# A change to a kernel

A Trainium2 kernel in raw Bass. Each change is traced through the code before it is run; then its result is given, and at the end why.

## The inputs

From the reference program:

~~~python
D_MODEL = 1024
BATCH = 1
SEQ = 256
DEPTH = 2
GRID_W = 64
CTX_LEN = 256
NORM_EPS = 1e-6
RW_HEAD_DIM = 64
RW_DIM = D_MODEL // 2
RW_HEADS = RW_DIM // RW_HEAD_DIM
RW_LORA_W = 32
RW_LORA_A = 32
RW_LORA_G = 96
RW_GN_EPS = 64e-5
RW_COLS = 3 * RW_DIM + 2 * RW_LORA_W + 2 * RW_LORA_A + RW_LORA_G
RW_SPLITS = (RW_DIM, 2 * RW_DIM, 3 * RW_DIM, 3 * RW_DIM + 2 * RW_LORA_W, 3 * RW_DIM + 2 * RW_LORA_W + 2 * RW_LORA_A)
MB_HEAD_DIM = 64
MB_DIM = D_MODEL // 2
MB_HEADS = MB_DIM // MB_HEAD_DIM
MB_GROUPS = 2
MB_STATE = 128
MB_CONV = 5
MB_CHUNK = 128
MB_XBC = MB_DIM + 2 * MB_GROUPS * MB_STATE
MB_COLS = MB_DIM + MB_XBC + 2 * MB_HEADS
MB_SPLITS = (MB_DIM, MB_DIM + MB_XBC)
MIX_IN = RW_COLS + MB_COLS
MIX_OUT = RW_DIM + MB_DIM
NA_HEAD_DIM = 64
NA_HEADS = D_MODEL // NA_HEAD_DIM
NA_KH = 8
NA_KW = 16
NA_QB = 16
NA_KB = 32
D_FF = 2816
N_EXPERTS = 8
TOP_K = 2
CONV_WIDTH = 3
D_CONV = 512
N_DIFF_HEADS = 4
DIFF_QK_DIM = 64
DIFF_V_DIM = 128
N_FOURIER_GROUPS = 8
def setup_inputs(seed=0):
    out = dict(first_inputs(seed))
    for name, value in second_inputs(seed + 1).items():
        if name != "x":
            out[name + "_2"] = value
    return out
def setup_inputs(seed=0):
    import zlib
    import numpy as np
    out = dict(_drawn_inputs(seed))
    spreads = {}
    factors = {'rw_w_up': 5.039,
     'rw_k_k': 2.896,
     'rw_k_a': 2.956,
     'rw_gn_w': 5.097,
     'rw_gn_b': 19.76,
     'mb_conv_b': 4.258,
     'mb_d': 4.603,
     'mb_norm_w': 2.811,
     'na_rpb': 27.257,
     'moe_router_b': 17.977,
     'ctx_2': 3.707,
     'ada_b_2': 5.807,
     'lambda_qk_2': 8.0,
     'subln_g_2': 8.0}
    for name, (base, spread) in spreads.items():
        noise = np.random.default_rng([zlib.crc32(name.encode()), seed]).standard_normal(out[name].shape)
        drawn = base * np.exp(spread * noise) if base else spread * noise
        out[name] = jnp.asarray(drawn.astype(out[name].dtype))
    for name, factor in factors.items():
        out[name] = (out[name] * factor).astype(out[name].dtype)
    return out
~~~

## The kernel

This version passes the check below. Parts that the changes do not touch are left out, as marked.

~~~python
import math
from contextlib import ExitStack
import numpy as np
import concourse.bass as bass
from concourse import mybir
F32 = mybir.dt.float32
ALU = mybir.AluOpType
ACT = mybir.ActivationFunctionType
AX = mybir.AxisListType
P = 128
D = 1024
KT = D // P
TC = 256
TL = 256
T = TC + TL
NCH = T // P
CTX, LAT = slice(0, TC), slice(TC, T)
# ... lines 18 to 29 left out
NE = 8
# ... lines 31 to 34 left out
CAP, GROUPS_OF = 96, 3
EXTRA = 5
MRING, MCOLS, PART = 14, 1408, 352
DOWN = [(p, c) for p in range(2) for c in range(PART // 32)]
# ... lines 39 to 43 left out
ADA = 24
# ... lines 45 to 69 left out
CONSTS = [("ident", 128), ("mean", 128), ("head", 128), ("upper", 128), ("upper_in", 128),
# ... lines 71 to 73 left out
          ("first", 64), ("ones", 128), ("count", 128), ("heads", 128), ("one", 64)]
# ... lines 75 to 82 left out
def constants():
# ... lines 84 to 90 left out
    c["one"] = np.broadcast_to(np.arange(64) == 31, (P, 64))
# ... lines 92 to 130 left out
def plan_slots(w):
    slots, first = [], {}
    def add(name, source, k0, kt, cols):
        first[name] = len(slots)
        for n0, width in cols:
            src = source[k0:k0 + kt * P, n0:n0 + width].rearrange("(k p) n -> p k n", p=P)
            slots.append((kt, width, src))
    def by(start, n, width=256):
        return [(start + n0, min(width, n - n0)) for n0 in range(0, n, width)]
# ... lines 140 to 166 left out
class Counts:
# ... lines 168 to 171 left out
    def did(self, engine, *names):
        self.count[engine] = self.count.get(engine, 0) + 1
        for name in names:
            assert (engine, name) not in self.values, (engine, name)
            self.values[engine, name] = self.count[engine]
        return 1
    def at(self, engine, name):
        return 1 if self.known is None else self.known[engine, name]
    def now(self, engine):
        return self.count[engine]
# ... lines 182 to 186 left out
def build(nc, w, out, counts, stop="end"):
    did, at, now = counts.did, counts.at, counts.now
    PE, AC, VE = "tensor", "scalar", "vector"
    PEM, ACM, VEM = "tensor, experts", "scalar, experts", "vector, experts"
    slots, first = plan_slots(w)
    with ExitStack() as ctx:
# ... lines 193 to 197 left out
        def cut(t, start, *dims):
            n = int(np.prod(dims))
            ap = t[:, start:start + n]
            if len(dims) == 2:
                ap = ap.rearrange("p (a b) -> p a b", a=dims[0])
            if len(dims) == 3:
                ap = ap.rearrange("p (a b c) -> p a b c", a=dims[0], b=dims[1])
            if len(dims) == 4:
                ap = ap.rearrange("p (a b c d) -> p a b c d", a=dims[0], b=dims[1], c=dims[2])
            return ap
# ... lines 208 to 216 left out
        arena = sb("arena", 15872)
        bank = [ctx.enter_context(nc.psum_tensor(f"bank{b}", [P, 512], F32))[:, :] for b in range(8)]
# ... lines 219 to 232 left out
        pe_done, act_done, vec_done = sem("pe_done"), sem("act_done"), sem("vec_done")
        pe_moe, ac_moe, ve_moe = sem("pe_moe"), sem("ac_moe"), sem("ve_moe")
# ... lines 235 to 238 left out
        block_info = ctx.enter_context(nc.sbuf_tensor("block_info", [1, 16], mybir.dt.int32))[:, :]
# ... lines 240 to 248 left out
        ADA_COLS = 2048
# ... lines 250 to 304 left out
        bm = [take(m, 4, P) for m in ("w0", "v", "ring 1")]
        zt = take("v", 4, P)
        POWER_BANK, GROW_BANK = (7, 2), (3, 4)
        def half_of(t, i, p, half):
            return cut(t[i][:, p, :], 256 * half, 2, P)
        xs, us = take("mix", 2, P), take("mix", 2, P)
        stt_ = take("mix", 2, P)
        state = take("mix", 8, P)
        G = cut(arena, 0, FT, T)
        sg = [tmpA, tmpB]
        chunk = [cut(arena, FT * T + 1024 * i, 4, 256) for i in range(CHUNKS)]
        sums = [cut(mix_t, 512 * ((i + 4) % SUMS), 2, 256) for i in range(SUMS)]
        later_rows = arena[:, 15360:15872]
        ROWS_BANK, TURNED_BANK = 6, 7
        q1 = cut(arena, 0, KT, TL)
        k1 = cut(mix_t, 0, KT, T)
        v1 = cut(arena, 2048, NCH, D)
        rb = cut(arena, 6144, 16, 6 * GRID_W)
        prt = [arena[:, 12288 + T * i:12288 + T * i + T] for i in range(7)] + [tmpA]
        pr = [prt[0:2], prt[2:4]]
        pt = [[cut(t, 0, NCH, P) for t in prt[i:i + 2]] for i in (4, 6)]
# ... lines 326 to 332 stand in the diff
        pm, pgw = cut(arena, 6720, 2, CAP), cut(arena, 6912, GROUPS_OF, 2, P)
        sgm = [cut(arena, 7680 + PART * i, PART) for i in range(2)]
        atok = cut(arena, 8384, 2, D)
        m_slots = [ring_t[:, MCOLS * i:MCOLS * i + MCOLS] for i in range(12)]
        m_slots += [arena[:, 13056 + MCOLS * i:13056 + MCOLS * i + MCOLS] for i in range(2)]
        UP_BANKS = ((0, 1, 2, 3, 4, 5), (6, 7, 0, 1, 2, 3))
        Y_BANKS = (6, 7, 5)
        lg, gates, ge, rank, chosen = (cut(small, 16 * i, 2, NE) for i in range(5))
        cmp_, cm2 = cut(small, 80, 2, NE, NE), cut(small, 208, 2, NE, NE)
        mx, sm = small[:, 336:338], small[:, 338:340]
        place = cut(small, 340, 2, NE)
        over, order = small[:, 356:372], small[:, 372:388]
        posb, gateb = cut(small, 388, 2, 14), cut(small, 416, 2, 14)
        which, w_pick, info = cut(small, 444, EXTRA, 16), cut(small, 524, EXTRA, 16), small[:, 604:620]
        place_past = cut(small, 620, 2, 2, NE)
        gb = cut(arena, 0, 4, TL)
        gc = cut(arena, 1024, 4, TL)
        vp = cut(arena, 2048, 4, TL + 2)
        q2, k2 = cut(arena, 3080, 4, TL), cut(arena, 4104, 4, T)
        v2 = cut(arena, 6152, NCH, 512)
        p2 = cut(arena, 8200, 2, 2, T)
# ... lines 354 to 368 left out
        CENTRED = {st: hT if st == 13 else aT for st in (5, 6, 7, 8, 9, 10, 11, 12, 13)}
# ... lines 370 to 373 left out
        def _(sy):
# ... lines 375 to 381 left out
            def ada_pair_in(u):
# ... lines 383 to 386 left out
                k, n0 = 2 * (u % 4), ADA_COLS * (1 + u // 4)
                sy.dma_start(ada_pair, ada_src[:, k:k + 2, n0:n0 + ADA_COLS]).then_inc(ada_more, 16)
# ... lines 389 to 395 left out
            def chunk_in(i):
# ... lines 397 to 400 left out
                src = w[("w_ada", "ada_w_2")[b]][layer].rearrange("(k p) n -> p k n", p=P)
                n0 = 256 * (n % ADA)
                sy.dma_start(chunk[i % CHUNKS], src[:, 4 * half:4 * half + 4, n0:n0 + 256]
# ... lines 404 to 412 left out
            while s < len(slots):
# ... lines 414 to 443 left out
                    chunks_in += 1
                while (0 < chunks_in < 2 * len(GROUP_OF) and
                       GROUP_OF[(chunks_in - CHUNKS) // 2] - 1 <= tile_of(s - RING)):
                    chunk_in(chunks_in)
                    chunks_in += 1
                if s == first["qkv"] + RING:
                    sy.wait_ge(pe_done, at(PE, ("ffn out", KT - 1)))
                    sy.wait_ge(vec_done, at(VE, ("chunk", 2 * len(GROUP_OF) - 1)))
                    sy.dma_start(rb.rearrange("p h n -> p (h n)"), w["bias"]).then_inc(bias_in, 16)
                if s == first["moe"]:
                    for old in range(s - RING, s):
                        sy.wait_ge(pe_done, at(PE, ("slot", old)))
                    per = at(PEM, ("per", "moe"))
                    def taken(i):
                        return ("up", i // 16, i % 16 // 2) if i < 32 else ("down", i - 32)
                    def block_in(e, expert):
                        one = bass.ds(expert, 1)
                        for i in range(ITEMS):
                            prev = i - MRING if i >= MRING else i + MRING * (uses(i) - 1)
                            sy.wait_ge(pe_moe, e * per + (at(PEM, taken(prev)) - (per if i < MRING else 0)))
# ... lines 464 to 478 stand in the diff
                    sy.wait_ge(vec_done, at(VE, "blocks"))
                    blocks = sy.value_load(block_info[0:1, 13:14], min_val=NE, max_val=NE + EXTRA)
                    with sy.Fori(NE - 1, blocks) as e:
                        expert = sy.value_load(block_info[0:1, bass.ds(e, 1)], min_val=0,
                                               max_val=NE - 1)
                        block_in(e, expert)
                    sy.wait_ge(pe_moe, blocks * per + per)
                load(s)
                if s == first["qkv"] + 11:
                    sy.wait_ge(vec_done, at(VE, ("norm", 2, KT - 1)))
                    sy.dma_start(hT[:, :, CTX], w["ctx2T"].rearrange("(k p) n -> p k n", p=P)
                                 ).then_inc(ctx2_in, 16)
                s += 1
            sy.wait_ge(act_done, at(AC, ("norm", 12, KT - 1, 1)))
            sy.dma_start(out.rearrange("(k p) n -> p k n", p=P), hT[:, :, LAT]).then_inc(stored, 16)
            sy.wait_ge(stored, 16)
        @block.tensor
        def _(pe):
            mm = nc.tensor.matmul
            def full(s):
# ... lines 499 to 537 left out
            def ada_tiles(k, ws, first_k, last_k):
                for t in range(4):
                    i = mm(bank[7][32 * t:32 * t + 2, :], csil[:, 0, k, :], ws[:, 512 * t:512 * t + 512],
                           start=first_k, stop=last_k, skip_group_check=True)
                return i
            def ada_turned(r):
                pe.wait_ge(act_done, at(AC, ("ada rows", r)))
                pick = ident[0:98, :].rearrange("p (t c) -> p t c", c=32)[:, :, 0:2]
                for q in range(4):
                    i = mm(bank[6][:, 8 * q:8 * q + 8], ada_rows[:, q * P:q * P + P], pick,
                           start=True, stop=True, skip_group_check=True)
# ... lines 549 to 566 left out
            for half in range(2):
                s = first["zg"] + half
                ws = full(s)
                for c in range(NCH):
                    for k in range(KT):
                        if half == 0 and c == 0:
                            normed(0, k)
                        i = mm(bank[2 + c][:, half * 256:half * 256 + 256], aT[:, k, c * P:c * P + P],
                               ws[:, k, :], start=(k == 0), stop=(k == KT - 1),
                               skip_group_check=True)
# ... lines 577 to 579 left out
            for c in range(NCH):
                for k in range(KT):
                    i = mm(bank[6][:, 16 * c:16 * c + 16], aT[:, k, c * P:c * P + P], ws[:, k, :],
                           start=(k == 0), stop=(k == KT - 1), skip_group_check=True)
# ... lines 584 to 586 left out
            def turned(name, src, b, sources=4):
                for m in range(sources):
                    i = nc.tensor.transpose(bank[b][:, m * P:m * P + P], src(m), ident)
                i.then_inc(pe_done, did(PE, name))
            def rkv_tile(n):
                s, m = first["rkv"] + n // 2, 96 if RKV[n] == 13 else P
                ws = full(s)
                for k in range(KT):
                    i = mm(bank[RKV_BANK[n]][0:m, :], ws[:, k, n % 2 * P:n % 2 * P + m], aT[:, k, :],
                           start=(k == 0), stop=(k == KT - 1), skip_group_check=True)
# ... lines 597 to 606 left out
            for g in range(2):
                for c in range(NCH):
                    cs_ = slice(c * P, c * P + P)
                    i = mm(bank[g][:, c * P:c * P + P], xb[:, 4 + g, cs_], xb[:, 6 + g, cs_],
                           start=True, stop=True, skip_group_check=True)
# ... lines 612 to 614 left out
            for c in range(NCH):
                for d in range(2):
                    i = mm(bank[6][:, 16 * c + 8 * d:16 * c + 8 * d + 8],
                           const("upper_in" if d == 0 else "lower_in"), a_tok[:, c, d, :],
                           start=True, stop=True, skip_group_check=True)
            i.then_inc(pe_done, did(PE, "cs"))
            u = 0
            for d in range(2):
                for step in range(NCH):
# ... lines 624 to 630 left out
                    for h in range(8):
                        i = mm(bank[h // 4][:, (h % 4) * P:(h % 4) * P + P],
                               a_tok[:, c, d, h:h + 1].broadcast_to([P, P]),
                               const("upper_in" if d == 0 else "lower_in"),
                               start=True, stop=True, skip_group_check=True)
# ... lines 636 to 641 left out
                    if u == 6:
                        pe.wait_ge(vec_done, at(VE, ("mods", 1)))
                        pe.wait_ge(act_done, at(AC, ("kk sq", 3)))
                        for j in range(4):
                            i = mm(bank[6][32 * j:32 * j + 32, :], const("head")[:, 48:80], kk_sq[j],
                                   start=True, stop=True, skip_group_check=True)
# ... lines 648 to 650 left out
                    if step:
                        for g in range(2):
                            i = mm(bank[3][:, 256 * g:256 * g + 256], xb[:, 6 + g, cs_],
                                   st_m[:, 256 * g:256 * g + 256], start=True, stop=True,
                                   skip_group_check=True)
                        i.then_inc(pe_done, did(PE, ("y off", u)))
                    pe.wait_ge(vec_done, at(VE, ("mt", u)))
                    for h in range(8):
                        i = mm(bank[2][:, h * HD:h * HD + HD], mt[:, h, :],
                               xdt[:, c, h * HD:h * HD + HD], start=True, stop=True,
                               skip_group_check=True)
                    i.then_inc(pe_done, did(PE, ("y diag", u)))
                    pe.wait_ge(vec_done, at(VE, ("xd2", u)))
                    for g in range(2):
                        i = mm(bank[4][:, 256 * g:256 * g + 256], bt[:, c, g * P:g * P + P],
                               xd2[:, 256 * g:256 * g + 256], start=True, stop=True,
                               skip_group_check=True)
# ... lines 668 to 740 left out
            def grams(u):
                pe.wait_ge(act_done, at(AC, ("bkt", u)))
                for jj in range(2):
                    for banks, src in (((6, 1), bh), ((0, 5), kh)):
                        for q in range(2):
                            hp = slice(64 * q, 64 * q + 64)
                            i = mm(bank[banks[q]][:, 256 * jj:256 * jj + 256], src[hp, jj, :],
                                   ar[u % 2][hp, jj, :], start=True, stop=True, skip_group_check=True)
                i.then_inc(pe_done, did(PE, ("grams", u)))
            def grams_a(u):
                pe.wait_ge(vec_done, at(VE, ("bb", u, 1)))
                for jj in range(2):
                    for q in range(2):
                        hp = slice(64 * q, 64 * q + 64)
                        i = mm(bank[(6, 1)[q]][:, P * jj:P * jj + P], ar[u % 2][hp, jj, 0:P],
                               bh[hp, jj, :], start=True, stop=True, skip_group_check=True)
                i.then_inc(pe_done, did(PE, ("A", u)))
            def two(b, o, lhs, rhs):
                for m in range(2):
                    i = mm(bank[b][:, o + P * m:o + P * m + P], lhs[:, m, :], rhs[:, m, :],
                           start=True, stop=True, skip_group_check=True)
# ... lines 762 to 795 left out
            for u, (d, c, pg) in enumerate(UNITS):
# ... lines 797 to 824 left out
                for jj in range(2):
                    mm(bank[0][:, P * jj:P * jj + P], ar[u % 2][:, jj, 0:P],
                       sin_[u % 2][:, jj, :], start=True, stop=False,
                       skip_group_check=True)
                    for q in range(2):
                        h = 4 * pg + 2 * jj + q
                        i = mm(bank[0][:, P * jj + HD * q:P * jj + HD * q + HD],
                               kb[u % 2][:, 2 * q + jj, 0:P],
                               vt[:, c, h * HD:h * HD + HD],
                               start=False, stop=True, skip_group_check=True)
# ... lines 835 to 847 left out
                for jj in range(2):
                    mm(bank[5][:, P * jj:P * jj + P], ar[u % 2][:, jj, P:2 * P],
                       sin_[u % 2][:, jj, :], start=(jj == 0), stop=False, skip_group_check=True)
                    for q in range(2):
                        h = 4 * pg + 2 * jj + q
                        mm(bank[5][:, P * jj + HD * q:P * jj + HD * q + HD],
                           kb[u % 2][:, 2 * q + jj, P:2 * P], vt[:, c, h * HD:h * HD + HD],
                           start=False, stop=False, skip_group_check=True)
# ... lines 856 to 858 left out
                for jj in range(2):
                    for q in range(2):
                        i = mm(bank[0][:, P * jj + HD * q:P * jj + HD * q + HD],
                               half_of(TD, 0, q, 1)[:, jj, :], xs[:, jj, HD * q:HD * q + HD],
                               start=True, stop=True, skip_group_check=True)
# ... lines 864 to 867 left out
                for jj in range(2):
                    j = 2 * pg + jj
                    mm(bank[6][:, P * jj:P * jj + P], bkt[u % 2][:, jj, :], us[:, jj, :],
                       start=True, stop=False, skip_group_check=True)
                    i = mm(bank[6][:, P * jj:P * jj + P], bkt[u % 2][:, 2 + jj, :],
                           vt[:, c, j * P:j * P + P], start=False, stop=True,
                           skip_group_check=True)
                i.then_inc(pe_done, did(PE, ("s", u)))
                for jj in range(2):
                    for q in range(2):
                        i = mm(bank[5][:, P * jj + HD * q:P * jj + HD * q + HD],
                               bb[u % 2][:, 2 * q + jj, P:2 * P], us[:, jj, HD * q:HD * q + HD],
                               start=False, stop=True, skip_group_check=True)
                i.then_inc(pe_done, did(PE, ("y", u)))
            def mix_part(j, ks):
                sl = first["mix_out"] + j // 2
                ws = full(sl)
                for k in ks:
                    src = mix[:, k, :] if k < 4 else ym_t[:, k - 4, :]
                    if j == 0 and k < 4:
                        pe.wait_ge(vec_done, at(VE, "o_rw" if k == 3 else ("o_rw", k)))
                    i = mm(bank[MIX_BANKS[j % 5]], ws[:, k, j % 2 * P:j % 2 * P + P], src,
                           start=(k == 4), stop=(k == 3), skip_group_check=True)
# ... lines 891 to 907 left out
            def sum_up(g):
                for q in QUADS_OF[g]:
# ... lines 910 to 912 left out
                    for t in range(4):
                        n = 4 * q + t
                        pe.wait_ge(vec_done, at(VE, ("chunk", 2 * n + 1)))
                        i = mm(bank[ROWS_BANK][32 * t:32 * t + 32, :], const("one", 64)[:, 31 - m:63 - m],
                               sums[n % SUMS].rearrange("p s n -> p (s n)"), start=(m == 0), stop=(m == 5),
                               skip_group_check=True)
# ... lines 919 to 996 left out
            def values(u):
# ... lines 998 to 1000 left out
                for q in range(2):
                    pe.wait_ge(act_done, at(AC, ("pt1", u, q)))
                    hd, o = 2 * j + q, 128 * (u % 2) + 64 * q
                    for m in range(NCH):
                        i = mm(bank[6][:, o:o + HD], pt[u % 2][q][:, m, :], v1[:, m, hd * HD:hd * HD + HD],
                               start=(m == 0), stop=(m == NCH - 1), skip_group_check=True)
# ... lines 1007 to 1043 left out
            for c in range(2):
                for k in range(KT):
                    if c == 0:
                        normed(3, k)
                    i = mm(bank[1][:, 8 * c:8 * c + 8], aT[:, k, TC + c * P:TC + c * P + P],
                           ws[:, k, :], start=(k == 0), stop=(k == KT - 1), skip_group_check=True)
            i.then_inc(pe_done, did(PE, "router"))
            for n in range(4):
                c, f0 = n // 2, 4 * (n % 2)
                for m in range(4):
                    i = nc.tensor.transpose(bank[2 + n][:, m * P:m * P + P],
                                            aT[:, f0 + m, TC + c * P:TC + c * P + P], ident)
                i.then_inc(pe_done, did(PE, ("atok", n)))
            pe.wait_ge(vec_done, at(VE, "chosen"))
            mm(bank[6][:, 0:8], const("upper"), chosen[:, 0, :], start=True, stop=True,
               skip_group_check=True)
            mm(bank[6][:, 8:16], const("upper"), chosen[:, 1, :], start=True, stop=False,
               skip_group_check=True)
            mm(bank[6][:, 8:16], const("ones"), chosen[:, 0, :], start=False, stop=True,
               skip_group_check=True)
            for c in range(2):
                i = mm(bank[6][:, 16:24], const("ones"), chosen[:, c, :], start=(c == 0),
                       stop=(c == 1), skip_group_check=True)
# ... lines 1067 to 1077 stand in the diff
                    for g in range(GROUPS_OF):
                        for q in range(4):
                            tq = slice(32 * q, 32 * q + 32)
                            i = mm(bank[q][:, 256 * half:256 * half + 256], yp[tq, g, P * half:P * half + P],
                                   pgt[tq, g, :], start=(g == 0), stop=(g == GROUPS_OF - 1),
                                   skip_group_check=True)
                return i
            pe.wait_ge(vec_done, at(VE, "P first"))
            pe.wait_ge(act_done, at(AC, ("atok", 3)))
            gather().then_inc(pe_done, did(PE, "gather first"))
            def expert_block(e, mark):
                def of_act(name):
                    pe.wait_ge(ac_moe, e * aper + at(ACM, name))
                def of_act_last(name):
# ... lines 1092 to 1097 stand in the diff
                for p in range(2):
                    for k in range(KT):
# ... lines 1100 to 1106 stand in the diff
                                of_vec(("hid", 0, g - 1))
# ... lines 1108 to 1114 stand in the diff
                                i.then_inc(pe_moe, mark(PEM, ("gu", p, g), *([("up", p, k)] if g == 2 else [])))
                        if k < KT - 1:
                            i.then_inc(pe_moe, mark(PEM, ("up", p, k)))
                for n, (p, c) in enumerate(DOWN):
                    ws = landed(32 + n)
                    for g in range(GROUPS_OF):
                        if n == 0 and g == 0:
                            of_vec(("gT", 0, 2))
                            of_vec(("hid", 1, 0))
                        if c == 0 and p == 1:
                            of_vec(("gT", 1, g))
                        for q in range(4):
                            i = mm(bank[Y_BANKS[g]][32 * q:32 * q + 32, 0:256],
                                   gT[:, p, g, 32 * c:32 * c + 32],
                                   ws[:, 256 * q:256 * q + 256], start=(n == 0),
                                   stop=(n == len(DOWN) - 1), skip_group_check=True)
                    i.then_inc(pe_moe, mark(PEM, ("down", n)))
                    if n == 7:
                        of_vec(("hid", 1, 2))
                        of_act_last(("y", 2))
                        outputs_back().then_inc(pe_moe, mark(PEM, "back"))
                    if n == 14:
                        of_vec(("h", KT - 1))
                        of_vec("Pg")
                        for g in range(GROUPS_OF):
                            for c in range(2):
                                i = nc.tensor.transpose(bank[1 + g // 2][:, 256 * (g % 2) + c * P:
                                                                         256 * (g % 2) + c * P + P],
                                                        pgw[:, g, c, :], ident)
                        i.then_inc(pe_moe, mark(PEM, "gates turned"))
                    if n == 16:
                        of_vec("P")
                        gather().then_inc(pe_moe, mark(PEM, "gather"))
            def marked(engine, *names):
                return 1
            for e in range(NE - 1):
                expert_block(e, marked)
            pe.wait_ge(vec_done, at(VE, "blocks"))
            blocks = pe.value_load(block_info[0:1, 13:14], min_val=NE, max_val=NE + EXTRA)
            with pe.Fori(NE - 1, blocks) as e:
# ... lines 1155 to 1160 stand in the diff
            squares_in(5, LAT)
            product("in2", first["in2"], 8, aT, LAT, [2, 3],
                    lambda j: pe.wait_ge(act_done, at(AC, ("in2", j))), of=5)
            pe.wait_ge(act_done, at(AC, ("in2", 15)))
            pe.wait_ge(act_done, at(AC, ("norm", 13, KT - 1, 0)))
            def turn(n):
                src = q2[:, n, :] if n < 4 else k2[:, n - 4, LAT]
                if n >= 2:
                    pe.wait_ge(vec_done, at(VE, ("rope", n - 2)))
                if n >= 4:
                    pe.wait_ge(act_done, at(AC, ("k2", n - 4)))
                mm(bank[6 + n % 2][:, 0:TL], const("turn"), src, start=True, stop=True
                   ).then_inc(pe_done, did(PE, ("turn", n)))
            for half in range(2):
                s = first["in2"] + 8 + half
                ws = full(s)
                for t in range(2):
                    j = 2 * half + t
                    if j >= 2:
                        pe.wait_ge(act_done, at(AC, ("k2", j - 2)))
                    for k in range(KT):
# ... lines 1182 to 1215 left out
            def values2(w_):
# ... lines 1217 to 1221 left out
                for m in range(NCH):
                    i = mm(bank[6 + w_ % 2][:, o:o + P], pt2[:, w_ % 2, m, :], v2[:, m, hd * P:hd * P + P],
                           start=(m == 0), stop=(m == NCH - 1), skip_group_check=True)
# ... lines 1225 to 1273 left out
            for c in range(2):
                for g in range(0, KT, 2):
                    if n >= 2:
                        pe.wait_ge(act_done, at(AC, ("fab", n - 2)))
                    for m in range(2):
                        if c == 0:
                            normed(9, g + m)
                        i = mm(bank[2 + n % 2][:, 256 * m:256 * m + 256],
                               aT[:, g + m, TC + c * P:TC + c * P + P], const("cs128", 256),
                               start=True, stop=True, skip_group_check=True)
# ... lines 1284 to 1299 left out
        def _(ac):
            act = nc.scalar.activation
            def square(st, sl, k):
                src = CENTRED[st] if st in CENTRED else hT
                act(SQUARES[st][:, k, sl], src[:, k, sl], ACT.Square
# ... lines 1305 to 1324 left out
            def apply(st, sl):
                for k in range(KT):
                    ac.wait_ge(vec_done, at(VE, ("norm", st, k)))
                    for s in range(2):
# ... lines 1329 to 1339 left out
                        src = hT if st == 13 else aT
                        act(dst[:, k, SEQS[s]], src[:, k, SEQS[s]], ACT.Identity, bias=bias,
                            scale=scale).then_inc(act_done, did(AC, ("norm", st, k, s)))
            def copy(name, dst, src, scale=1.0):
                act(dst, src, ACT.Copy, scale=scale).then_inc(act_done, did(AC, name))
# ... lines 1345 to 1368 left out
            ac.wait_ge(act_done, now(AC))
            act(flat, flat, ACT.Exp, scale=-1.0).then_inc(act_done, did(AC, "exp abs"))
            ac.wait_ge(act_done, now(AC))
            act(flat, flat, ACT.Ln, bias=1.0).then_inc(act_done, did(AC, "ln"))
            act(a_neg, row("mb_a_log", 16), ACT.Exp).then_inc(act_done, did(AC, "a_neg"))
            def own(n):
                ac.wait_ge(pe_done, at(PE, ("rkv", n)))
                j = RKV[n]
                if j == 13:
                    act(llg[0:96, :], bank[RKV_BANK[n]][0:96, :], ACT.Copy, scale=mu0g[0:96, :]
                        ).then_inc(act_done, did(AC, ("own", n)))
                else:
                    dst = llw if j == 12 else (r_, k_, v_)[j // 4][:, j % 4, :]
                    act(dst, bank[RKV_BANK[n]], ACT.Copy, scale=mu0[:, j:j + 1]
# ... lines 1383 to 1429 left out
            for j in range(4):
                ac.wait_ge(pe_done, at(PE, ("ym turned", j)))
                act(ym_t[:, j, :], bank[LATE_BANKS[0][j]], ACT.Copy, scale=col("mb_norm_w", j)
# ... lines 1433 to 1536 left out
            weights(0)
            for u in range(len(NA_UNITS)):
                if u + 1 < len(NA_UNITS):
                    weights(u + 1)
                for q in range(2):
                    ac.wait_ge(pe_done, at(PE, ("pt1", u, q)))
                    copy(("pt1", u, q), pt[u % 2][q], cut(bank[4 + q], 0, NCH, P))
            for k in range(KT):
                ac.wait_ge(vec_done, at(VE, ("centre", 13, k)))
                square(13, CTX, k)
            for k in range(KT):
                if k == 4:
                    root(13, CTX)
                ac.wait_ge(vec_done, at(VE, ("na res", k)))
                square(3, LAT, k)
            norm(3, LAT)
            ac.wait_ge(vec_done, at(VE, "lg max"))
            act(small[:, 32:48], small[:, 32:48], ACT.Exp).then_inc(act_done, did(AC, "ge"))
            for n in range(4):
                ac.wait_ge(pe_done, at(PE, ("atok", n)))
                copy(("atok", n), atok[:, n // 2, 512 * (n % 2):512 * (n % 2) + 512], bank[2 + n])
# ... lines 1558 to 1569 stand in the diff
            act(small[:, 700:701], small[:, 604:605], ACT.Copy).then_inc(ac_moe, per)
            blocks = ac.value_load(block_info[0:1, 13:14], min_val=NE, max_val=NE + EXTRA)
            with ac.Fori(0, blocks) as e:
                def of_pe(name):
                    ac.wait_ge(pe_moe, e * pper + at(PEM, name))
                for p in range(2):
                    for g in range(GROUPS_OF):
                        n = GROUPS_OF * p + g
                        of_pe(("gu", p, g))
                        if n >= 2:
                            ac.wait_ge(ve_moe, e * vper + at(VEM, ("hid", (n - 2) // 3, (n - 2) % 3)))
                        act(sgm[n % 2], bank[UP_BANKS[p][2 * g]][:, 0:PART], ACT.Silu
                            ).then_inc(ac_moe, did(ACM, ("sg", p, g)))
# ... lines 1583 to 1590 stand in the diff
            counts.values[ACM, ("per", "moe")] = counts.count[ACM] - per
            squares_after(4, LAT, "moe res")
            norm(4, LAT)
            centred_squares(5, LAT)
            norm(5, LAT)
            for j in range(16):
                ac.wait_ge(pe_done, at(PE, ("in2", j)))
                src = bank[2 + j % 2][:, 0:TL]
                if j < 8:
                    copy(("in2", j), (gb if j < 4 else gc)[:, j % 4, :], src)
                elif j < 12:
                    copy(("in2", j), vp[:, j - 8, 1:TL + 1], src)
                else:
                    copy(("in2", j), q2[:, j - 12, :], src, HD ** -0.5)
            for j in range(4):
                ac.wait_ge(pe_done, at(PE, ("k2", j)))
                copy(("k2", j), k2[:, j, :], bank[2 + j % 2])
            for n in range(8):
                ac.wait_ge(pe_done, at(PE, ("v2", n)))
                copy(("v2", n), v2[:, n % 4, 256 * (n // 4):256 * (n // 4) + 256],
                     bank[4 + n % 2][:, 0:256])
# ... lines 1612 to 1657 left out
        def _(ve):
# ... lines 1659 to 1673 left out
            def scaled(st, sl):
# ... lines 1675 to 1677 left out
                ve.wait_ge(vec_done, now(VE))
                src = CENTRED[st] if st in CENTRED else hT
                dst = hT if st == 13 else aT
                for k in range(KT):
                    V.tensor_tensor(dst[:, k, sl], src[:, k, sl], tmpA[:, 0:n], ALU.mult
# ... lines 1683 to 1688 left out
            def op(name, ins):
                ins.then_inc(vec_done, did(VE, name))
                ve.wait_ge(vec_done, now(VE))
            def residual(name, j, src, gate, seqs):
                for s in seqs:
                    part = src[:, SEQS[s]] if len(seqs) == 2 else src
# ... lines 1695 to 1707 left out
            def scales(stages):
                ve.wait_ge(vec_done, now(VE))
# ... lines 1710 to 1721 left out
            def products_by_partition(ns):
                for n in ns:
                    b = LATER[n // ADA][0]
                    for k in range(KT):
# ... lines 1726 to 1728 left out
                        for s in range(2 if k else 0):
# ... lines 1730 to 1732 left out
                            else:
                                ve.wait_ge(vec_done, now(VE) - 1)
# ... lines 1735 to 1737 left out
            def columns_out(g):
# ... lines 1739 to 1743 left out
                for c in range(4):
                    s_, half = c // 2, c % 2
                    src = cut(bank[TURNED_BANK], c * P, 4, 32)[:, :, 0:6].rearrange("p t m -> p m t")
# ... lines 1747 to 1750 left out
                    V.tensor_tensor(dst, src, add.rearrange("p (m t) -> p m t", t=4), ALU.add
# ... lines 1752 to 1813 left out
            ve.wait_ge(vec_done, now(VE))
            u = 0
            for d in range(2):
# ... lines 1817 to 1820 left out
                for step in range(NCH):
# ... lines 1822 to 1826 left out
                    ve.wait_ge(vec_done, now(VE))
# ... lines 1828 to 2008 left out
            for u, (d, c, pg) in enumerate(UNITS):
# ... lines 2010 to 2053 left out
                ve.wait_ge(vec_done, now(VE))
# ... lines 2055 to 2100 left out
            def maxima(u):
# ... lines 2102 to 2108 left out
                ve.wait_ge(vec_done, now(VE))
# ... lines 2110 to 2162 left out
            op("top 2", V.tensor_tensor(gates, chosen, ge, ALU.mult))
            op("gate sum", V.tensor_reduce(sm, gates, AX.X, ALU.add))
            op("gate 1/sum", V.reciprocal(mx, sm))
            op("gates", V.tensor_tensor(gates, gates, wide(mx[:, :, None], 2, NE), ALU.mult))
# ... lines 2167 to 2171 left out
            op("gateb", V.tensor_copy(gateb[:, :, 0:NE], gates))
            for c in range(2):
                V.tensor_scalar(pm[:, c, :], const("count", CAP), posb[:, c, 0:1], None, ALU.is_equal
# ... lines 2175 to 2177 left out
            for i in range(2):
                op(("over", i), V.tensor_scalar(over[:, NE * i:NE * i + NE], bank[6][:, 16:24],
                                                CAP * (i + 1) + 0.5, None, ALU.is_gt))
            for i in range(2):
                op(("order part", i), V.tensor_tensor(cmp_[:, i], cut(const("first", 64), 0, NE, NE),
                                                      wide(over[:, None, NE * i:NE * i + NE], NE, NE), ALU.mult))
# ... lines 2184 to 2189 left out
                                                        ALU.is_equal, ALU.mult))
            op("posb rest", V.memset(posb[:, :, NE:14], -1.0))
            op("gateb rest", V.memset(gateb[:, :, NE:14], 0.0))
            for i in range(2):
                op(("past", i), V.tensor_scalar(place_past[:, :, i, :], place, -float(CAP * (i + 1)), None, ALU.add))
            which4 = which.rearrange("p i (m e) -> p i m e", m=2)
            pick4 = w_pick.rearrange("p i (m e) -> p i m e", m=2)
            for c in range(2):
                op(("posb", c, 0), V.tensor_tensor(
                    w_pick, which, wide(place_past[:, c].rearrange("p m e -> p (m e)")[:, None, :], EXTRA, 16),
                    ALU.mult))
                op(("posb", c), V.tensor_reduce(posb[:, c, NE:NE + EXTRA], w_pick, AX.X, ALU.add))
                op(("gateb", c, 0), V.tensor_tensor(
                    pick4, which4, wide(gates[:, c, :][:, None, None, :], EXTRA, 2, NE), ALU.mult))
                op(("gateb", c), V.tensor_reduce(gateb[:, c, NE:NE + EXTRA], w_pick, AX.X, ALU.add))
            op("info 0", V.tensor_copy(info[:, 0:14], const("count", 14)))
            op("expert 0", V.tensor_tensor(pick4, which4, wide(const("count", 8)[:, None, None, :], EXTRA, 2, NE),
                                           ALU.mult))
            op("expert", V.tensor_reduce(info[:, NE:NE + EXTRA], w_pick, AX.X, ALU.add))
            op("over sum", V.tensor_reduce(info[:, 13:14], over, AX.X, ALU.add))
            op("blocks 0", V.tensor_scalar(info[:, 13:14], info[:, 13:14], float(NE), None, ALU.add))
# ... lines 2211 to 2217 stand in the diff
            def back_added(f, inc, counter, name):
                V.scalar_tensor_tensor(hT[:, f, LAT], bank[f // 2][:, 256 * (f % 2):256 * (f % 2) + 256],
                                       mod(0, 1, 5, f, 1), hT[:, f, LAT], ALU.mult, ALU.add
                                       ).then_inc(inc, did(counter, (name, f)))
            with ve.Fori(0, blocks) as e:
                def of_pe(name):
                    ve.wait_ge(pe_moe, e * pper + at(PEM, name))
                def of_pe_last(name):
                    ve.wait_ge(pe_moe, e * pper + (at(PEM, name) - pper))
                def hidden_turned(p, g):
                    ve.wait_ge(ve_moe, e * per + at(VEM, ("hid", p, g)))
                    V.transpose(gT[:, p, g, :], hid[:, p, g, :]).then_inc(ve_moe, did(VEM, ("gT", p, g)))
                of_pe_last("gather")
                for c in range(2):
                    V.tensor_scalar(pm[:, c, :], const("count", CAP), posb[:, c, bass.ds(e + 1, 1)], None,
                                    ALU.is_equal).then_inc(ve_moe, did(VEM, "P" if c else "P 0"))
                of_pe_last("gates turned")
                for g in range(GROUPS_OF):
                    slots_ = const("count", CAP)[:, 32 * g:32 * g + 32]
                    for c in range(2):
                        V.tensor_scalar(cut(pgw[:, g, c, :], 0, 4, 32), wide(slots_[:, None, :], 4, 32),
                                        posb[:, c, bass.ds(e, 1)], gateb[:, c, bass.ds(e, 1)], ALU.is_equal,
                                        ALU.mult).then_inc(ve_moe, did(VEM, "Pg" if g * c == 2 else ("Pg", g, c)))
                for p in range(2):
                    for g in range(GROUPS_OF):
                        of_pe(("gu", p, g))
                        ve.wait_ge(ac_moe, e * aper + at(ACM, ("sg", p, g)))
                        V.tensor_tensor(hid[:, p, g, :], sgm[(GROUPS_OF * p + g) % 2],
                                        bank[UP_BANKS[p][2 * g + 1]][:, 0:PART], ALU.mult
                                        ).then_inc(ve_moe, did(VEM, ("hid", p, g)))
                        if g:
                            hidden_turned(p, g - 1)
                    hidden_turned(p, GROUPS_OF - 1)
# ... lines 2251 to 2256 stand in the diff
            for f in range(KT):
                back_added(f, vec_done, VE, "moe res")
            ve.wait_ge(vec_done, now(VE))
            norm(4, LAT)
            norm(5, LAT)
            V.memset(vp[:, :, 0:1], 0.0).then_inc(vec_done, did(VE, "vp edge 0"))
            V.memset(vp[:, :, TL + 1:TL + 2], 0.0).then_inc(vec_done, did(VE, "vp edge 1"))
            lq = cut(row("lambda_qk_2", 256), 0, 2, 2, 64)
            op("lam products", V.tensor_tensor(lprod[:, 0:2, :], lq[:, :, 0, :], lq[:, :, 1, :], ALU.mult))
            op("lam sums", V.tensor_reduce(lamv[:, 0:2], lprod[:, 0:2, :], AX.X, ALU.add))
            ve.wait_ge(act_done, at(AC, ("in2", 11)))
            op("gc v", V.tensor_tensor(vp[:, :, 1:TL + 1], vp[:, :, 1:TL + 1], gc, ALU.mult))
            for j in range(4):
                dst = mix[:, j, LAT]
                op(("conv2", j, 0), V.tensor_scalar(dst, vp[:, j, 0:TL], col("conv_w_2", j), None, ALU.mult))
                for tap in (1, 2):
                    op(("conv2", j, tap), V.scalar_tensor_tensor(dst, vp[:, j, tap:tap + TL],
                                                                 col("conv_w_2", 4 * tap + j), dst,
                                                                 ALU.mult, ALU.add))
                V.tensor_tensor(dst, dst, gb[:, j, :], ALU.mult
                                ).then_inc(vec_done, did(VE, "o_conv" if j == 3 else ("o_conv", j)))
            for n in range(8):
                src = q2[:, n, :] if n < 4 else k2[:, n - 4, LAT]
# ... lines 2280 to 2282 left out
                op(("rope cos", n), V.tensor_tensor(src, src, const("cos", 256), ALU.mult))
                op(("rope", n), V.tensor_tensor(src, src, rt[:, n % 2, :], ALU.add))
# ... lines 2285 to 2318 left out
            def add_scaled(name, j, src, gate):
                op((name, j, "gated"), V.tensor_scalar(tmpA[:, 0:TL], src, mod(*gate, j, 1), None, ALU.mult))
# ... lines 2321 to 2327 left out
            def mlp(i, st):
                norm(st, LAT)
                for j in range(F2T):
# ... lines 2331 to 2334 left out
                    ve.wait_ge(vec_done, now(VE))
# ... lines 2336 to 2346 left out
INPUTS = ("w_ada", "ada_w_2", "mix_w_in", "mix_w_out", "rw_w_up", "rw_a_up", "rw_g_up",
          "ffn_w1", "ffn_w3", "ffn_w2", "na_w_qkv", "na_w_out", "moe_router_w",
          "moe_w1", "moe_w3", "moe_w2", "w_in_2", "w_out_mix_2", "w_out_fourier_2",
# ... lines 2350 to 2396 left out
~~~

## The check

Each version is built for the chip and then run in the instruction-level simulator with its race detector on. The run must end, and the outputs must be finite and agree with the reference within bounds. A version can fail by a data race, a semaphore race, a deadlock, NaN or inf, wrong values, a read of memory that it has not written, or a refusal by the build. The simulator fills memory that was never written with NaN and refuses most reads of bytes that still belong to an earlier tile.

## Change 1, to the kernel above

~~~diff
--- before.py
+++ after.py
@@ -326,7 +326,7 @@
         negmax, esum, rsum = (cut(small, 32 * i, 16, 2) for i in range(3))
         otok, o1 = cut(a_t, 0, 2, D), cut(a_t, 2048, KT, TL)
         NA_UNITS = [(j, qt) for j in range(KT) for qt in range(2)]
-        ac_ = cut(arena, 0, KT, CAP)
+        ac_ = cut(arena, 0, GROUPS_OF, 256)
         hid = cut(arena, 768, 2, GROUPS_OF, PART)
         gT = cut(arena, 2880, 2, GROUPS_OF, PART)
         yp, pgt = cut(arena, 5184, GROUPS_OF, 256), cut(arena, 5952, GROUPS_OF, 256)
@@ -464,15 +464,13 @@
                             dst = m_slots[i % MRING]
                             if i < 32:
                                 k, n0 = i % 16 // 2, MCOLS * (i // 16)
-                                src = w["moe_w3" if i % 2 else "moe_w1"][0]
-                                src = src[one, k * P:k * P + P, n0:n0 + MCOLS]
+                                src = w["moe_w3" if i % 2 else "moe_w1"][0][one, :, n0:n0 + MCOLS]
+                                src = src.rearrange("e (t r) n -> (e t) r n", t=4)[:, 32 * k:32 * k + 32, :]
                             else:
                                 p, c = DOWN[i - 32]
                                 src = w["moe_w2"][0][one, MCOLS * p:MCOLS * p + MCOLS, :]
                                 src = src.rearrange("e (t r) n -> (e t) r n", t=4)[:, 32 * c:32 * c + 32, :]
                                 dst = dst[:, 0:D]
-                            if i < 32:
-                                src = src.rearrange("e p n -> p (e n)")
                             sy.dma_start(dst, src).then_inc(m_full[i % MRING], 16)
                     with sy.Fori(0, NE - 1) as e:
                         block_in(e, e)
@@ -1067,11 +1065,12 @@
             i.then_inc(pe_done, did(PE, "places"))
             vper, aper = at(VEM, ("per", "moe")), at(ACM, ("per", "moe"))
             def gather():
-                for f in range(KT):
+                for g in range(GROUPS_OF):
                     for c in range(2):
-                        i = mm(bank[0 if f >= 4 else 4][:, (f % 4) * CAP:(f % 4) * CAP + CAP],
-                               atok[:, c, f * P:f * P + P], pm[:, c, :], start=(c == 0), stop=(c == 1),
-                               skip_group_check=True)
+                        for q in range(4):
+                            i = mm(bank[4 * (g // 2)][32 * q:32 * q + 32, 256 * (g % 2):256 * (g % 2) + 256],
+                                   pm[:, c, 32 * g:32 * g + 32], atok[:, c, 256 * q:256 * q + 256],
+                                   start=(c == 0), stop=(c == 1), skip_group_check=True)
                 return i
             def outputs_back():
                 for half in range(2):
@@ -1092,6 +1091,8 @@
                     pe.wait_ge(ac_moe, e * aper + (at(ACM, name) - aper))
                 def of_vec(name):
                     pe.wait_ge(ve_moe, e * vper + at(VEM, name))
+                def of_vec_last(name):
+                    pe.wait_ge(ve_moe, e * vper + (at(VEM, name) - vper))
                 def landed(i):
                     pe.wait_ge(m_full[i % MRING], e * (16 * uses(i)) + 16 * (i // MRING + 1))
                     return m_slots[i % MRING]
@@ -1100,7 +1101,8 @@
                         ws = [landed(16 * p + 2 * k + i) for i in range(2)]
                         for g in range(GROUPS_OF):
                             if k == 0 and p == 0 and g == 0:
-                                of_act_last("gathered")
+                                of_vec_last(("gathered", GROUPS_OF - 1))
+                                of_act_last("gates")
                             if k == 0 and p == 0 and g == 2:
                                 of_act_last(("y", 2))
                             if k == 0 and p == 1 and g:
@@ -1108,7 +1110,7 @@
                             for i_ in range(2):
                                 b = bank[UP_BANKS[p][2 * g + i_]]
                                 for t in range(4):
-                                    i = mm(b[32 * t:32 * t + 32, 0:PART], ac_[:, k, 32 * g:32 * g + 32],
+                                    i = mm(b[32 * t:32 * t + 32, 0:PART], ac_[:, g, 32 * k:32 * k + 32],
                                            ws[i_][:, PART * t:PART * t + PART], start=(k == 0),
                                            stop=(k == KT - 1), skip_group_check=True)
                             if k == KT - 1:
@@ -1155,6 +1157,7 @@
                 expert_block(e, did)
             counts.values[PEM, ("per", "moe")] = counts.count[PEM] - per
             pe.wait_ge(ac_moe, blocks * aper + aper)
+            pe.wait_ge(ve_moe, blocks * vper + vper)
             outputs_back().then_inc(pe_done, did(PE, "back last"))
             squares_in(4, LAT)
             mean_after(5, 4)
@@ -1558,12 +1561,6 @@
             apply(13, CTX)
             per = at(ACM, ("per", "moe"))
             pper, vper = at(PEM, ("per", "moe")), at(VEM, ("per", "moe"))
-            def gathered(name, inc, counter):
-                for h in range(2):
-                    act(ac_[:, 4 * h:4 * h + 4, :], cut(bank[4 - 4 * h], 0, 4, CAP), ACT.Copy
-                        ).then_inc(inc, did(counter, name if h else (name, 0)))
-            ac.wait_ge(pe_done, at(PE, "gather first"))
-            gathered("gathered first", act_done, AC)
             ac.wait_ge(act_done, now(AC))
             ac.wait_ge(vec_done, at(VE, "blocks"))
             counts.count[ACM] = per
@@ -1583,8 +1580,6 @@
                 of_pe("gates turned")
                 act(pgt[:, 0:2, :], cut(bank[1], 0, 2, 256), ACT.Copy).then_inc(ac_moe, did(ACM, "gates 0"))
                 act(pgt[:, 2, :], bank[2][:, 0:256], ACT.Copy).then_inc(ac_moe, did(ACM, "gates"))
-                of_pe("gather")
-                gathered("gathered", ac_moe, ACM)
                 of_pe(("down", len(DOWN) - 1))
                 for g in range(GROUPS_OF):
                     act(yp[:, g, :], bank[Y_BANKS[g]][:, 0:256], ACT.Copy).then_inc(ac_moe, did(ACM, ("y", g)))
@@ -2211,7 +2206,13 @@
             op("blocks", V.tensor_copy(block_info[0:1, 0:14], info[0:1, 0:14]))
             per = at(VEM, ("per", "moe"))
             pper, aper = at(PEM, ("per", "moe")), at(ACM, ("per", "moe"))
+            def gathered(g, inc, counter, name):
+                V.transpose(ac_[:, g, :], bank[4 * (g // 2)][:, 256 * (g % 2):256 * (g % 2) + 256]
+                            ).then_inc(inc, did(counter, (name, g)))
             ve.wait_ge(pe_done, at(PE, "gather first"))
+            for g in range(GROUPS_OF):
+                gathered(g, vec_done, VE, "gathered first")
+            ve.wait_ge(vec_done, now(VE))
             counts.count[VEM] = per
             V.memset(small[:, 701:702], 0.0).then_inc(ve_moe, per)
             blocks = ve.value_load(block_info[0:1, 13:14], min_val=NE, max_val=NE + EXTRA)
@@ -2251,6 +2252,9 @@
                 of_pe("back")
                 for f in range(KT):
                     back_added(f, ve_moe, VEM, "h")
+                of_pe("gather")
+                for g in range(GROUPS_OF):
+                    gathered(g, ve_moe, VEM, "gathered")
                 ve.wait_ge(ve_moe, e * per + now(VEM))
             counts.values[VEM, ("per", "moe")] = counts.count[VEM] - per
             ve.wait_ge(pe_done, at(PE, "back last"))
~~~

### Trace

1. The diff, in order.
 - `ac_` becomes `cut(arena, 0, GROUPS_OF, 256)`.
 - The `moe_w1`/`moe_w3` DMA source changes its row order, and the rearrange for `i < 32` goes.
 - `gather()` writes slots on partitions and features on columns, in banks 4 and 0.
 - `of_vec_last` is added. Block start waits on `("gathered", 2)` of `ve_moe` and "gates" of `ac_moe`.
 - The up matmuls read `ac_[:, g, 32k:32k+32]`.
 - A `ve_moe` wait is added before "back last".
 - ScalarE loses its first copies, its loop copies and the waits on "gather first" and "gather".
 - VectorE gains three transposes before the loop and three in each trip.

2. Space. `ac_` was 8*96 = 768 columns and is now 3*256 = 768. `hid` still starts at 768, so no neighbour is touched.

3. Does the gather produce the right rows? For g, q it writes `bank[4 * (g // 2)][32q:32q+32, 256*(g%2):+256]` with stationary `pm[:, c, 32g:32g+32]` (K=128 tokens, M=32) and moving `atok[:, c, 256q:+256]`. Partition 32q+i, column j then holds slot 32g+i, feature 256q+j. g=0 takes bank 4 columns 0-255, g=1 bank 4 columns 256-511, g=2 bank 0 columns 0-255. Each column range is at most 1 KiB of a 2 KiB bank, and start partitions are 0, 32, 64, 96.

4. Do the start flags destroy a sum? The Trainium skill's PSUM page says `first_mm` clears the bits, not the data, over the bank and the quadrants written. In bank 4, g=0 runs c=0 for q=0..3, then c=1 for q=0..3, and is complete. Only then does g=1, c=0 clear the bits of each quadrant. The finished data of g=0 stays, and g=1's c=1 finds its bits set. No groups are open together in one bank and quadrant.

5. Does the transpose match the weights? VectorE transposes 32x32 blocks in place of one full transpose. Input block (q, k) has element (i, r) = slot 32g+i, feature 256q+32k+r. The output puts it at partition 32q+r, column 32k+i of `ac_[:, g]`. The matmul for k takes `ac_[:, g, 32k:32k+32]`: partition 32q+r is feature 256q+32k+r.
 The weight DMA splits 1024 rows as t=4, r=256 and takes `[:, 32k:32k+32]`, so destination partition 32t+r receives row 256t+32k+r. For k=0, partition 33 is row 257 on both sides; for k=3, 256+96+1 = 353; for k=7, partition 127 is 768+224+31 = 1023. The eight k cover every row once. Columns stay n0 = 0 or 1408, with 2816 in total.

6. DMA shape. The source is [4, 32, 1408] into [128, 1408], both 180224 elements. The `moe_w2` branch sends [4, 32, 1024] to [128, 1024] in the same form, and here e has size 1 and stride 1024 rows = 4*256 rows, so the merge is exact. The blocking is on the DRAM side; the SBUF side steps partitions in dim 0 only. Each transfer still adds 16 to `m_full`, so `landed` keeps its thresholds. The slowest source dim of 4 only narrows the engine spread.

7. Is the new operand legal? `V.transpose` reads fp32 [128, 256] from PSUM, writes fp32 to SBUF, and has 8 whole blocks per row. VectorE may read PSUM, there is one PSUM input, and the fp32 transpose already serves `hid` to `gT`. The Trainium skill does not state a rule against a PSUM source. A small uncertainty remains about the builder.

8. First trip. VectorE waits for "gather first", transposes g=0,1,2, waits `vec_done >= now(VE)`, and only afterwards issues the memset that adds `per` to `ve_moe`. PE block 0 waits `0*vper + (at - vper)`, which is between 1 and per, so it cannot pass before that memset, and `ac_` is fully written. "gates" at e=0 is met by ScalarE's opening increment of `per`; no earlier gates copy exists to protect. `ac_` lies over old `q1`, whose PE reads precede "gather first" in the matmul order.

9. Count. VEM per trip is P 2, Pg 6, hid 6, gT 6, h 8, gathered 3 = 31. Opening 31 gives names from 32 up; `("gathered", 2)` is the last, 62. At block e=1, PE waits 31 + (62-31) = 62, exactly the end of trip 0. At e=6 it waits 6*31+31 = 217, the opening 31 plus six trips. The names are distinct, so the assertion in `did` holds, and `per` is derived from the count. The end-of-trip wait `e * per + now(VEM)` stands after the new transposes.

10. Middle trip, PSUM. After the gather at n=16, PE writes only Y banks 5, 6, 7. VectorE reads 4 and 0 and ScalarE reads 1 and 2 for the gates. The next up pass writes 0 and 1 first, then 2, 3, 4, 5. Does dropping ScalarE's "gathered" wait expose banks 1 and 2? `of_act_last("gates")` covers both gate copies. Bank 0 and bank 4 are covered by gathered 2. Bank 5 and later 6, 7 are covered by `("y", 2)` at g == 2. Before the gather itself, "gates turned" at n=14 waited for `("h", 7)`, so bank 0 is free, and `("hid", 1, 2)` at n=7 frees bank 4.

11. `ac_` reuse. The transposes wait `of_pe("gather")`, which follows all up matmuls of the block; the Trainium skill's TensorE page says matmuls complete in program order. So no stationary read of `ac_` is pending when VectorE overwrites it. `pm` is still rewritten only after `of_pe_last("gather")`.

12. Deadlock? VectorE at trip end needs PE n=16, which needs P of the same trip, issued earlier on VectorE. PE block e+1 needs that trip's transposes. ScalarE needs gates turned and the last down, and neither depends on a later VectorE trip. No cycle forms.

13. Removed ScalarE waits. Its later loop writes to `sgm`, `pgt` and `yp` each follow an `of_pe` wait, and the opening write touches only `small` column 700. Nothing printed refers to the removed ACM names. Left-out lines could not be checked for "gathered first".

14. Last trip. `blocks * vper + vper` equals the opening amount plus all trips, so it is reachable. It also orders the final bank 0 transpose before `outputs_back` writes banks 0-3. With blocks = 13, `posb` index 13 exists and holds -1, so the surplus gather yields zeros. All bank columns read were written, so no NaN enters.

15. Weighing: layout, counts and bank ownership all close. The riskiest access is the VectorE read of bank 0 and bank 4 before the next up pass, closed by `of_vec_last(("gathered", GROUPS_OF - 1))` and, after the loop, by the added `ve_moe` wait. The forecast is that the version passes, with slight doubt on builder acceptance of the PSUM transpose.

Verdict before the run: it passes the check (chance of passing: 90 in 100).

### Result

The version passed the check. It also gave the right result on a Trainium2 chip.

## Why change 1 passed

A near version failed with a data race:

~~~text
PsumBankConflict: PSUM bank conflict (core 0): PE WRITE(bank1) and the earlier Activation READ(bank1) both use PSUM bank 1, partitions 0-31, and nothing orders them: the earlier instruction is Activation instruction #802 and engine PE is only synchronized with Activation instructions through #801.
Prior Instruction I-16513 : ACT Activation wait:S[pe_moe]>=R[Activation_tmp_16510] out=[dt.float32@arena_set+5952:[[15872, 128], [1, 512]]] in=[dt.float32@bank1_set:[[512, 128], [1, 512]], 0, 1, 0] func=ActivationFunctionType.Copy  update:S[ac_moe]++1
[cut]
~~~

From that version to this one:

~~~diff
--- before.py
+++ after.py
@@ -1103,4 +1103,5 @@
                             if k == 0 and p == 0 and g == 0:
                                 of_vec_last(("gathered", GROUPS_OF - 1))
+                                of_act_last("gates")
                             if k == 0 and p == 0 and g == 2:
                                 of_act_last(("y", 2))
@@ -1157,4 +1158,5 @@
             counts.values[PEM, ("per", "moe")] = counts.count[PEM] - per
             pe.wait_ge(ac_moe, blocks * aper + aper)
+            pe.wait_ge(ve_moe, blocks * vper + vper)
             outputs_back().then_inc(pe_done, did(PE, "back last"))
             squares_in(4, LAT)
~~~

The easiest place to break was bank 1 between two blocks. ScalarE copies the turned gates out of it with `act(pgt[:, 0:2, :], cut(bank[1], 0, 2, 256), ACT.Copy)`. The next block's first up matmuls write banks 0 and 1 at `g == 0`, since `UP_BANKS[0]` starts `(0, 1, ...)`.

Before the change, `of_act_last("gathered")` also covered this copy: the `gathered` copies stood behind it on the ScalarE queue and incremented the same `ac_moe`. The change moves them to VectorE, whose transposes do not wait for the same block's gates copies. `of_vec_last(("gathered", GROUPS_OF - 1))` therefore says nothing about bank 1, and `of_act_last(("y", 2))` comes only at `g == 2`. The added `of_act_last("gates")` restores the order.

The near version lacked that line. Its message names an ACT Copy from bank 1 to arena+5952, which is `pgt`, and a PE write to bank 1 on partitions 0-31. The PE instruction is not printed; it is likely the next block's up matmul with `t` 0. The rule comes from the message and the PSUM page: two engines on one bank and quadrant must be ordered.

The near version also lacked `pe.wait_ge(ve_moe, blocks * vper + vper)`, which orders the last transposes before `outputs_back()`. That omission alone: not run.

The trace in hindsight. The forecast was right. Step 10 decided it: it asked what the removed ScalarE wait had protected and closed banks 1 and 2 with `of_act_last("gates")`. Step 14 closed the end of the loop.

Step 3 is false: "g=0 takes bank 4 columns 0-255, g=1 bank 4 columns 256-511, g=2 bank 0". With `4 * (g // 2)`, g=0 and g=1 use bank 0 and g=2 uses bank 4. Step 4 repeats it in "In bank 4, g=0 runs"; the bank shared by two groups is bank 0. The flag argument holds there unchanged.

The recount gives 31 increments a trip, 62 and 217, as in step 9. Step 13 left unprinted uses of "gathered first" open. The pass settles that, and step 7's doubt about the builder accepting the PSUM transpose.

To carry over. When copies move from one engine to another, check which earlier reads on the old engine's queue the removed semaphore wait also covered, and that each PSUM bank they read is still ordered before its next matmul write.
